# A change to a kernel

A Trainium2 kernel in raw Bass. Each change is traced through the code before it is run; then its result is given, and at the end why.

## The inputs

From the reference program:

~~~python
D_MODEL = 2048
BATCH = 1
SEQ = 512
DEPTH = 1
MLA_V_DIM = 128
MLA_HEADS = (D_MODEL // 2) // MLA_V_DIM
MLA_NOPE_DIM = 128
MLA_ROPE_DIM = 64
MLA_QK_DIM = MLA_NOPE_DIM + MLA_ROPE_DIM
Q_LORA_RANK = 512
KV_LORA_RANK = 512
ROPE_THETA = 10000.0
SWA_HEAD_DIM = 64
SWA_HEADS = (D_MODEL // 2) // SWA_HEAD_DIM
SWA_KV_HEADS = 2
SWA_GROUP = SWA_HEADS // SWA_KV_HEADS
WINDOW = 128
NUM_BUCKETS = 32
MAX_DISTANCE = 128
Q_BLOCK = 128
MIX_WIDTH = MLA_HEADS * MLA_V_DIM + SWA_HEADS * SWA_HEAD_DIM
D_FF = ((-(-8 * D_MODEL // 3)) + 255) // 256 * 256
IN_SIZES = (Q_LORA_RANK, KV_LORA_RANK, MLA_ROPE_DIM,
            SWA_HEADS * SWA_HEAD_DIM, SWA_KV_HEADS * SWA_HEAD_DIM, SWA_KV_HEADS * SWA_HEAD_DIM)
IN_WIDTH = sum(IN_SIZES)
RMS_EPS = 1e-6
NEG_INF = -1e30
kernel_name = "hymba_mla_swa_sink_t5_sandwich"
_drawn_inputs = setup_inputs
def setup_inputs(seed: int = 0) -> dict:
    key = jax.random.key(seed)
    ks = jax.random.split(key, 20)
    f32 = jnp.float32
    def w(k, shape, fan_in):
        return jax.random.normal(k, shape, f32) * fan_in ** -0.5
    def gain(k, shape):
        return 1.0 + 0.05 * jax.random.normal(k, shape, f32)
    x = jax.random.normal(ks[0], (BATCH, SEQ, D_MODEL), f32)
    positions = jnp.broadcast_to(jnp.arange(SEQ, dtype=jnp.int32)[None, :], (BATCH, SEQ))
    return {
        "x": x,
        "positions": positions,
        "g_mix_pre": gain(ks[1], (DEPTH, D_MODEL)),
        "w_in": w(ks[2], (DEPTH, D_MODEL, IN_WIDTH), D_MODEL),
        "g_cq": gain(ks[3], (DEPTH, Q_LORA_RANK)),
        "g_ckv": gain(ks[4], (DEPTH, KV_LORA_RANK)),
        "w_uq": w(ks[5], (DEPTH, Q_LORA_RANK, MLA_HEADS * MLA_QK_DIM), Q_LORA_RANK),
        "w_ukv": w(ks[6], (DEPTH, KV_LORA_RANK, MLA_HEADS * (MLA_NOPE_DIM + MLA_V_DIM)), KV_LORA_RANK),
        "sinks": 0.5 * jax.random.normal(ks[7], (DEPTH, SWA_HEADS), f32),
        "rel_bias": 0.5 * jax.random.normal(ks[8], (NUM_BUCKETS, SWA_HEADS), f32),
        "w_o": w(ks[9], (DEPTH, MIX_WIDTH, D_MODEL), MIX_WIDTH),
        "g_mix_post": gain(ks[10], (DEPTH, D_MODEL)),
        "g_ffn_pre": gain(ks[11], (DEPTH, D_MODEL)),
        "w_gate": w(ks[12], (DEPTH, D_MODEL, D_FF), D_MODEL),
        "w_up": w(ks[13], (DEPTH, D_MODEL, D_FF), D_MODEL),
        "w_down": w(ks[14], (DEPTH, D_FF, D_MODEL), D_FF),
        "g_ffn_post": gain(ks[15], (DEPTH, D_MODEL)),
    }
def setup_inputs(seed=0):
    import zlib
    import numpy as np
    out = dict(_drawn_inputs(seed))
    spreads = {}
    factors = {'sinks': 8.0}
    for name, (base, spread) in spreads.items():
        noise = np.random.default_rng([zlib.crc32(name.encode()), seed]).standard_normal(out[name].shape)
        drawn = base * np.exp(spread * noise) if base else spread * noise
        out[name] = __import__('jax').numpy.asarray(drawn.astype(out[name].dtype))
    for name, factor in factors.items():
        out[name] = (out[name] * factor).astype(out[name].dtype)
    return out
~~~

## The kernel

This version passes the check below. Parts that the changes do not touch are left out, as marked.

~~~python
import math
from contextlib import ExitStack
import numpy as np
import concourse.bass as bass
from concourse import mybir
F32 = mybir.dt.float32
F32R = mybir.dt.float32r
I32 = mybir.dt.int32
ALU = mybir.AluOpType
ACT = mybir.ActivationFunctionType
AX = mybir.AxisListType
P = 128
D = 2048
S = 512
DFF = 5632
TB = S // P
KD = D // P
LORA = 512
KL = LORA // P
# ... lines 20 to 28 left out
EPS = 1e-6
NEG = -1e30
MLA_SCALE = 1.0 / math.sqrt(NOPE + ROPE)
SWA_SCALE = 1.0 / math.sqrt(SWA_DIM)
# ... lines 33 to 45 stand in the diff
Q_OUT = Q_MLA + 2 * PAIRS
# ... lines 47 to 54 left out
PT_W = 512 + 384 + 512
# ... lines 56 to 61 left out
    for _ in range(4):
# ... lines 63 to 69 left out
    half = NUM_BUCKETS // 2
# ... lines 71 to 79 left out
    half = ROPE // 2
    f = np.float32(ROPE_THETA) ** (-np.arange(half, dtype=np.float32) / np.float32(half))
    return np.tile(f.astype(np.float32), P // half)[:, None]
def build(nc, x, positions, g_mix_pre, w_in, g_cq, g_ckv, w_uq, w_ukv, sinks, rel_bias, w_o,
          g_mix_post, g_ffn_pre, w_gate, w_up, w_down, g_ffn_post, buckets, inv_freq, out):
    ctx = ExitStack()
    with ctx:
        base = nc.sbuf_base + 31 & ~31
        def sb(name, kb, shape, dt=F32):
            return nc.alloc_sbuf_tensor_at(name, shape, dt, offset=base + int(kb * 1024))
        def sem(name):
            return ctx.enter_context(nc.semaphore(name))
        assert nc.sbuf_top - base >= int(222.5 * 1024)
# ... lines 93 to 98 stand in the diff
        small = sb("small", 221.5, [P, 112])
        cos_t = sb("cos_t", 50, [P, S])
# ... lines 101 to 109 left out
        gckv, gcq = gains[:, 2 * KD:2 * KD + KL], gains[:, 2 * KD + KL:]
# ... lines 111 to 127 left out
        w_ms, w_y, w_a = (sb(n, 170 + 2 * i, [P, S]) for i, n in enumerate(("w_ms", "w_y", "w_a")))
        rcol0 = sb("rcol0", 176, [P, TB, P])
# ... lines 130 to 147 stand in the diff
        bias_t = [sb(f"bias{b}", kb, [P, 4, 256]) for b, kb in enumerate((206, 154))]
        sp = [sb(f"sp{b}", kb, [P, 4, 256]) for b, kb in enumerate((210, 214, 186, 190))]
        qn = [sb("qn_hi", 70, [P, 2, S], F32R), sb("qn_lo", 74, [P, 2, S], F32R)]
# ... lines 151 to 155 left out
        t_sb = sb("t_sb", 206, [P, S])
        t_a = sb("t_a", 208, [P, S])
# ... lines 158 to 164 stand in the diff
        mixt = [sb(f"mixt{kg}", kb, [P, 2, 2, 4, 256], F32R) for kg, kb in enumerate((150, 166, 134, 118))]
# ... lines 166 to 206 left out
        bank = [pair_[i // 2][:, i % 2, :] for i in range(8)]
# ... lines 208 to 213 left out
        raw_in = [sem(f"raw_in{i}") for i in range(2)]
# ... lines 215 to 232 left out
        sq_added = sem("sq_added")
        s_norm = sem("s_norm")
        hi_ready = sem("hi_ready")
        sumsq_x = sem("sumsq_x")
        root_done = sem("root_done")
        squares = sem("squares")
# ... lines 239 to 243 left out
        s_out = sem("s_out")
        s_low = sem("s_low")
# ... lines 246 to 262 left out
        ukv_hi = sem("ukv_hi")
# ... lines 264 to 286 left out
        lo_ready = sem("lo_ready")
        link_s = sem("link_s")
        brow_ready = sem("brow_ready")
        gain_cols = sem("gain_cols")
        mean_done = sem("mean_done")
        rcol_ready = sem("rcol_ready")
        rrow_ready = sem("rrow_ready")
        act_l = sem("act_l")
        angle_done = sem("angle_done")
        taken = sem("taken")
        normed = sem("normed")
        q_lo = sem("q_lo")
        s_max = sem("s_max")
# ... lines 300 to 302 left out
        r_in = sem("r_in")
        r_done = sem("r_done")
# ... lines 305 to 319 left out
        used = sem("used")
        sumsq_c = sem("sumsq_c")
# ... lines 322 to 324 left out
        s_pv = sem("s_pv")
        m_proj = sem("m_proj")
        r_swap = sem("r_swap")
# ... lines 328 to 342 left out
            return t[:, :].rearrange("p (k n) -> p k n", k=KD)
# ... lines 344 to 351 stand in the diff
                return [(whi[slot][:, :], o_raw[(q - Q_OUT) % 3][:, :], wlo[slot][:, :])]
            if q == Q_KR:
# ... lines 354 to 360 left out
            for c0, w, a in ((0, NOPE, 0), (NOPE, ROPE, 2 * NOPE)):
                hi, lo = (k4(t, 384)[:, :, a:a + 2 * w].rearrange("p k (h n) -> p k h n", h=2)
                          for t in (whi[slot], low_part(q)))
                out_.append((hi, src[:, :, :, c0:c0 + w], lo))
            return out_
# ... lines 366 to 376 stand in the diff
        N_PAIRS = N_KR + PER_PAIR * PAIRS
        N_MIX = N_PAIRS + KD
        N_KG2 = N_PAIRS - 1 + 4
        N_ROTATED = N_KR + PER_PAIR * (PAIRS - 1) + 7
        UNITS = 16
        HALF_PANELS = {2: (0, 0), 4: (1, 0), 8: (0, 1), 12: (1, 1)}
        def split_hi(q, slot):
            if q >= Q_OUT:
                nc.scalar.wait_ge(o_in[(q - Q_OUT) % 3], 16 * ((q - Q_OUT) // 3 + 1))
            else:
                nc.scalar.wait_ge(raw_in[slot], q * 8 if slot == 0 else (q - 1) * 8 + 16)
# ... lines 388 to 394 left out
        def split_lo(q, slot):
            nc.vector.wait_ge(hi_ready, q + 1)
            for hi, src, dst in split_parts(q, slot):
                last = nc.vector.tensor_tensor(dst, src, f(hi), ALU.subtract)
            last.then_inc(lo_ready, 1)
# ... lines 400 to 411 left out
            return bank[3 if h % 2 and h < MLA_HEADS - 1 else 7]
# ... lines 413 to 424 stand in the diff
            half, g, j = i // 16, i // 8 % 2, i % 8
# ... lines 426 to 448 left out
        PLAIN = 7 * (ITERS - 1)
        FORMS = PLAIN + 4
        PLAIN_BLOCKS = ((0, 0, 0), (1, 0, 1), (2, 1, 0), (3, 1, 1))
# ... lines 452 to 520 left out
        LOADS = {}
# ... lines 522 to 747 left out
        def _(pool):
# ... lines 749 to 760 left out
            for b in range(2):
# ... lines 762 to 791 stand in the diff
                                    base=0, pattern=[[-1, P]], channel_multiplier=1).then_inc(made_m, 1)
            for t in mp:
                nc.gpsimd.memset(t[:, 2, 384:512], 0.0).then_inc(made_m, 1)
            for p in range(1, PAIRS):
                pool.wait_ge(r_in, p + 1)
                swap_halves(t_b, t_sb)
            def add_t2_to_b11(half):
                s1, s2, _ = slots(0)
                pool.wait_ge(u_lo, unit_no(0, 0, 2 * half + 1) + 1)
                pool.wait_ge(g_sum, half + 3)
                nc.gpsimd.dma_start(w_slot[s1][half][:, :, :], w_slot[s2][half][:, :, :],
                                    accum_op=ALU.add).then_inc(t3_in[half], 16)
# ... lines 804 to 806 left out
        def _(act):
            def copy_hi(dst, src, scale=None):
                if scale is None:
                    nc.scalar.activation(dst, src, ACT.Copy).then_inc(act_h, 1)
                else:
                    nc.scalar.activation(dst, src, ACT.Copy, scale=scale).then_inc(act_h, 1)
# ... lines 813 to 872 left out
            def transposed_out(u):
                if u >= 2:
                    act.wait_ge(s_pv, u - 1)
                for kb, h in halves(u):
# ... lines 877 to 896 stand in the diff
                    for hd in range(4):
# ... lines 898 to 912 stand in the diff
                    load_band(0)
                if q == Q_SQ + 1:
                    load_band(1)
                for s in panel_windows(q):
# ... lines 917 to 960 stand in the diff
            def exponentials(h):
# ... lines 962 to 967 left out
            def transposed_hi(h):
                if h >= 2:
                    act.wait_ge(m_pv, h - 1)
                for i, (o, w) in enumerate(PT_PARTS):
                    act.wait_ge(m_t, 3 * h + i + 1)
                    nc.scalar.activation(mpt[h % 2][0][:, o:o + w], bank[4 + i][:, 0:w],
                                         ACT.Copy).then_inc(m_hi, 1)
            def head_out(h):
                act.wait_ge(m_pv, h + 1)
                nc.scalar.activation(mix_m[:, h, :], value_bank(h), ACT.Copy).then_inc(m_out, 1)
# ... lines 978 to 989 left out
# ... lines 990 to 995 stand in the diff
                    act.wait_ge(m_pv, 2 * p)
                copy_from(m_proj, proj + 5, vn[0][:, 0:2, :], bank[2].rearrange("p (t n) -> p t n", t=2))
                for hh in range(2):
                    copy_from(r_done, p + 2, qr[hh][64 * hh:64 * hh + 64, :], t_a[64 * hh:64 * hh + 64, :])
                if p == PAIRS - 1:
                    act.wait_ge(s_out, UNITS)
# ... lines 1002 to 1011 left out
                else:
# ... lines 1013 to 1018 stand in the diff
# ... lines 1019 to 1293 left out
        def _(dve):
# ... lines 1295 to 1299 left out
            def sub_lo(dst, src, hi):
                lows[0] += 1
                dve.wait_ge(act_h, lows[0])
                nc.vector.tensor_tensor(dst, src, f(hi), ALU.subtract).then_inc(act_l, 1)
# ... lines 1304 to 1357 left out
            def angles():
                for c in two_pi_pieces():
                    link(nc.vector.scalar_tensor_tensor(out=ang[:, :], in0=kh[:, :], scalar=-2048.0 * c,
                                                        in1=ang[:, :], op0=ALU.mult, op1=ALU.add))
                    link(nc.vector.scalar_tensor_tensor(out=ang[:, :], in0=kk[:, :], scalar=-c, in1=ang[:, :],
# ... lines 1363 to 1380 stand in the diff
                    rows, other = slice(64 * e, 64 * e + 64), slice(64 - 64 * e, 128 - 64 * e)
# ... lines 1382 to 1385 left out
            def value_add(u):
                gh, _, n, _ = unit(u)
                dve.wait_ge(s_low, u + 1)
                for e in range(2):
                    high, low = (t[0:64, 256 * e:256 * e + 256].rearrange("p (c n) -> p c n", c=2)
                                 for t in (bank[7], pv_low))
                    c0 = 2 * (gh % 2)
                    last = nc.vector.tensor_tensor(mix_s[gh // 2][64 * e:64 * e + 64, c0:c0 + 2, P * n:P * n + P],
                                                   high, low, ALU.add)
                last.then_inc(s_out, 1)
            def reciprocal_of(u):
                dve.wait_ge(s_exp, u + 1)
# ... lines 1398 to 1405 stand in the diff
                    if n == 0:
                        dve.wait_ge(band_in[gh % 2], 16 * (gh // 2 + 1))
# ... lines 1408 to 1414 stand in the diff
                    link(last)
                    heads = slice(4 * gh, 4 * gh + 4)
                    nc.vector.scalar_tensor_tensor(out=stat(s, NEGM), in0=stat(s, MAXI), scalar=-SWA_SCALE,
                                                   in1=sink_neg[:, heads], op0=ALU.mult,
                                                   op1=ALU.min).then_inc(s_max, 1)
                    dve.wait_ge(s_max, s + 1)
                    nc.vector.tensor_tensor(stat(s, SINKN), stat(s, NEGM), sink[:, heads],
                                            ALU.add).then_inc(s_sink, 1)
                if 1 <= s < UNITS + 1:
                    reciprocal_of(s - 1)
                if 3 <= s < UNITS + 3:
                    u = s - 3
                    for kb, h in halves(u):
# ... lines 1428 to 1448 stand in the diff
                    nc.vector.tensor_tensor(kraw[64:128, :], kraw[0:64, :], kr_low[0:64, :], ALU.add)
                    nc.vector.tensor_tensor(kraw[0:64, :], kraw[0:64, :], kr_low[0:64, :],
                                            ALU.add).then_inc(taken, 1)
                elif what == "sk":
                    for i in range(4):
                        g, e = i // 2, i % 2
                        last = take(skd[64 * e:64 * e + 64, g, :], slice(64 * g, 64 * g + 64))
                    last.then_inc(taken, 1)
# ... lines 1457 to 1465 stand in the diff
                if q == 2:
                    angles()
                if q == 3:
# ... lines 1469 to 1497 stand in the diff
                if h >= 2:
                    dve.wait_ge(m_t, 3 * (h - 1))
                for i in range(TB):
                    w = P * (i + 1)
                    dve.wait_ge(m_qk, 4 * h + i + 1)
                    nc.vector.tensor_tensor_reduce(
                        mp[h % 2][:, i, 0:w], bank[i][:, 0:w], tri[:, 384 - P * i:512], 1.0, -3e38,
                        ALU.add, ALU.max, stat(h, MAXI)[:, i:i + 1]).then_inc(m_max, 1)
                dve.wait_ge(m_max, 4 * h + 4)
                nc.vector.tensor_scalar(stat(h, NEGM), stat(h, MAXI), -MLA_SCALE, None,
                                        ALU.mult).then_inc(m_neg, 1)
            def probabilities(h):
                dve.wait_ge(m_exp, 4 * h + 4)
                link(nc.vector.reciprocal(stat(h, RECI), stat(h, TOTAL)))
                for i in range(TB):
                    blk = mp[h % 2][:, i, 0:P * (i + 1)]
                    nc.vector.tensor_scalar(blk, blk, stat(h, RECI)[:, i:i + 1], None,
                                            ALU.mult).then_inc(m_norm, 1)
            def transposed_lo(h):
                for i, (o, w) in enumerate(PT_PARTS):
# ... lines 1518 to 1538 stand in the diff
                sub_lo(kn[1][:, 1, :], bank[1], kn[0][:, 1, :])
                sub_lo(vn[1][:, 0:2, :], bank[2].rearrange("p (t n) -> p t n", t=2), vn[0][:, 0:2, :])
# ... lines 1541 to 1967 left out
        def _(pe):
# ... lines 1969 to 1987 left out
            def first_panels(q, k):
                hi, lo = k16(whi[q]), k16(wlo[q])
# ... lines 1990 to 2027 left out
            for k in range(8, KD):
# ... lines 2029 to 2050 stand in the diff
                    last.then_inc(s_qk, 1)
                if 3 <= s < UNITS + 3:
                    u = s - 3
                    if u == 0:
                        pe.wait_ge(taken, Q_SQ + 1)
                    pe.wait_ge(s_norm, u + 1)
                    for kb, h in halves(u):
                        if h >= 3:
                            pe.wait_ge(s_lo, h - 2)
                        for cc in range(2):
                            for e in range(2):
                                o = P * (2 * e + cc)
                                last = nc.tensor.transpose(half_bank(h)[:, o:o + P],
                                                           sp[u % 4][:, 2 * cc + e, P * kb:P * kb + P], ident[:, :])
                        last.then_inc(s_t, 1)
                if s >= 4:
                    u = s - 4
                    gh, g, n, lo = unit(u)
                    if u >= 1:
                        pe.wait_ge(s_out, u)
                    parts = [(kb, h, i) for kb, h in halves(u) for i in range(2)]
                    for m, (kb, h, i) in enumerate(parts):
                        pe.wait_ge(s_lo, h + 1)
                        last = nc.tensor.matmul(bank[7], sv_parts[:, n - 1 + kb, g, :], spt[u % 2][i][:, kb, :],
                                                start=m == 0, stop=m == len(parts) - 1)
                    last.then_inc(s_pv, 1)
            pe.wait_ge(gain_cols, 2)
            for q in range(2, N_IN):
# ... lines 2079 to 2084 stand in the diff
                        nc.tensor.matmul(in_bank(q), hi[:, k, :], act_hi0[:, k, :], start=k == 0, stop=False)
                        last = nc.tensor.matmul(in_bank(q), hi[:, k, :], act_lo0[:, k, :], start=False,
                                                stop=k == KD - 1)
# ... lines 2088 to 2102 stand in the diff
            def rotary_queries(p):
                q = Q_MLA + 2 * p
                pe.wait_ge(lo_ready, q + 1)
                if p:
                    pe.wait_ge(m_max, 4 * (2 * p - 1) + 1)
                hi, lo = k4(whi[q % 2], 384), k4(low_part(q), 384)
                for k in range(KL):
                    r = [w[:, k, 2 * NOPE:384] for w in (hi, lo)]
                    last = three(bank[0], r, (cq[0][:, k, :], cq[1][:, k, :]), k == 0, k == KL - 1)
                last.then_inc(m_proj, 1)
            def queries(p, hh):
# ... lines 2114 to 2119 stand in the diff
                    last = three(bank[1 + hh], (hi[:, k, c0:c0 + P], lo[:, k, c0:c0 + P]),
                                 (cq[0][:, k, :], cq[1][:, k, :]), k == 0, k == KL - 1)
                last.then_inc((m_proj, used)[hh], 1)
            def keys_of(p, hh):
                hi, lo = k4(whi[Q_UKV % 2]), k4(low_part(Q_UKV + 2 * p))
# ... lines 2125 to 2128 left out
                last.then_inc(m_proj, 1)
            def values_of(p, t, b):
                hi, lo = k4(whi[Q_UKV % 2]), k4(low_part(Q_UKV + 2 * p))
# ... lines 2132 to 2135 left out
                if t % 2:
                    last.then_inc((m_proj, used)[t // 2], 1)
            def scores(h):
                p, hh = h // 2, h % 2
                done = N_KR + PER_PAIR * p
                for i in (range(TB) if hh else (0, 1, 3, 2)):
                    if hh:
                        pe.wait_ge(m_max, 4 * (h - 1) + i + 1)
                    elif i < 3:
# ... lines 2145 to 2150 stand in the diff
                pe.wait_ge(act_l, done + 7)
# ... lines 2152 to 2170 left out
            def values(h):
                p, hh = h // 2, h % 2
# ... lines 2173 to 2182 left out
            def out_product(i, k, t):
                half, g, j, cb, kg = o_panel(i)
                q = Q_OUT + i
                hi, lo = k4(whi[q % 2]), k4(wlo[q % 2])
                if i < 8 and j % 2 == 0 and t == 0:
                    pe.wait_ge(act_l, N_KG2 - 3 + k if i == 0 else N_PAIRS + 2 * j + k + 1)
# ... lines 2189 to 2195 left out
            def out_products(i):
                for n, t in ([(k, t) for k in range(4) for t in range(2)] if i % 8 < 6
                             else [(k, t) for t in range(2) for k in range(4)]):
                    last = out_product(i, n, t)
# ... lines 2200 to 2221 stand in the diff
                    pe.wait_ge(m_out, 2 * p - 1)
                else:
                    pe.wait_ge(s_out, UNITS)
# ... lines 2225 to 2231 left out
                else:
                    pe.wait_ge(lo_ready, Q_OUT + 1)
# ... lines 2234 to 2390 left out
~~~

## The check

Each version is built for the chip and then run in the instruction-level simulator with its race detector on. The run must end, and the outputs must be finite and agree with the reference within bounds. A version can fail by a data race, a semaphore race, a deadlock, NaN or inf, wrong values, a read of memory that it has not written, or a refusal by the build. The simulator fills memory that was never written with NaN and refuses most reads of bytes that still belong to an earlier tile. The race detector takes semaphore waits and drains, with what follows from them, as order. Queue order serves between TensorE's matmuls and transposes, except in the row-tile case below; on another engine it does not order a compute instruction's write after an earlier compute instruction's read, whatever the distance. It also counts as data races, when nothing orders them, two engines on one PSUM bank and 32-partition quadrant, reads included; two matmuls from different row tiles of one tiling mode into one bank and quadrant; and two Pool instructions in which different Q7 cores both read or both write the same 16 partitions, the cores being counted from each operand's start partition. A wait on an engine's compute instruction covers its earlier compute instructions. Most reads of SBUF or PSUM bytes last written under another tensor's name are refused, padding included.

## Change 1, to the kernel above

~~~diff
--- before.py
+++ after.py
@@ -33,13 +33,15 @@
 C_Q, C_KV, C_KR, C_SQ = 0, 512, 1024, 1088
 C_SK = C_SQ + SWA_HEADS * SWA_DIM
 C_SV = C_SK + 128
-IN_PANELS = ([("ckv", j, C_KV + P * j) for j in range(KL)] + [("cq", j, C_Q + P * j) for j in range(KL)]
-             + [("kr", 0, C_KR), ("sk", 0, C_SK), ("sv", 0, C_SV)]
-             + [("sq", j, C_SQ + P * j) for j in range(8)])
+IN_PANELS = ([("cq", j, C_Q + P * j) for j in range(KL)] + [("sk", 0, C_SK), ("sv", 0, C_SV)]
+             + [("sq", j, C_SQ + P * j) for j in range(8)]
+             + [("ckv", j, C_KV + P * j) for j in range(KL)] + [("kr", 0, C_KR)])
 N_IN = len(IN_PANELS)
 Q_KR = [what for what, _, _ in IN_PANELS].index("kr")
 Q_SQ = [what for what, _, _ in IN_PANELS].index("sq")
 Q_UNITS = Q_SQ + 2
+Q_CKV = [what for what, _, _ in IN_PANELS].index("ckv")
+LATENT_AT = (KL, Q_KR)
 PAIRS = MLA_HEADS // 2
 Q_MLA = N_IN
 Q_UKV = Q_MLA + 1
@@ -93,6 +95,7 @@
         raw = [sb(f"raw{i}", 8 * i, [P, 2048]) for i in range(2)]
         whi = [sb(f"whi{i}", 16 + 8 * i, [P, 2048], F32R) for i in range(2)]
         wlo = [sb(f"wlo{i}", 32 + 8 * i, [P, 2048], F32R) for i in range(2)]
+        wlo_ckv = sb("wlo_ckv", 178, [P, 2048], F32R)
         wlo_raw = [sb(f"wlo_raw{i}", 8 * i, [P, 2048], F32R) for i in range(2)]
         ident = sb("ident", 220, [P, P])
         ones = sb("ones", 221, [P, P])
@@ -130,18 +133,19 @@
         rrow0 = sb("rrow0", 160, [P, S])
         ckv = [sb("ckv_hi", 118, [P, KL, S], F32R), sb("ckv_lo", 126, [P, KL, S], F32R)]
         cq = [sb("cq_hi", 134, [P, KL, S], F32R), sb("cq_lo", 142, [P, KL, S], F32R)]
-        craw = [sb("craw_kv", 150, [P, KL, S]), sb("craw_q", 162, [P, KL, S])]
+        craw = [sb("craw_q", 142, [P, KL, S]), sb("craw_kv", 126, [P, KL, S])]
+        latent = (cq, ckv)
         skd = sb("skd", 150, [P, 2, S])
         svt = sb("svt", 154, [P, S])
         kraw = sb("kraw", 158, [P, S])
         kr_low = sb("kr_low", 156, [P, S])
         sqt = sb("sqt", 176, [P, S])
-        sq_sum = sb("sq_sum", 204, [P, S])
+        sq_sum = [sb("sq_sum_q", 204, [P, S]), sb("sq_sum_kv", 150, [P, S])]
         sq = [sb(f"sq{i}", 150 + 2 * i, [P, S]) for i in range(2)]
         sq_parts = [sb(f"sq_parts{i}", 162 + 8 * i, [P, 4, S], F32R) for i in range(2)]
         sk_parts = [sb("sk_hi", 178, [P, 2, S], F32R), sb("sk_lo", 182, [P, 2, S], F32R)]
         sv_parts = sb("sv_parts", 194, [P, TB, 2, P], F32R)
-        mix_s = [sb("mix_s0", 198, [P, 4, S]), sb("mix_s1", 102, [P, 4, S])]
+        mix_s = [sb("mix_s0", 198, [P, 4, S]), sb("mix_s1", 162, [P, 4, S])]
         pv_low = sb("pv_low", 48, [P, 512])
         spt = [[sb(f"spt{b}_hi", 32 + 8 * b, [P, 2, 512], F32R), sb(f"spt{b}_lo", 36 + 8 * b, [P, 2, 512], F32R)]
                for b in range(2)]
@@ -158,7 +162,7 @@
         t_b = sb("t_b", 210, [P, S])
         kr_a = sb("kr_a", 174, [P, S])
         kr_b = sb("kr_b", 176, [P, S])
-        mpt = [[sb("mpt0_hi", 110, [P, PT_W], F32R), sb("mpt0_lo", 162, [P, PT_W], F32R)],
+        mpt = [[sb("mpt0_hi", 110, [P, PT_W], F32R), sb("mpt0_lo", 102, [P, PT_W], F32R)],
                [sb("mpt1_hi", 186, [P, PT_W], F32R), sb("mpt1_lo", 191.5, [P, PT_W], F32R)]]
         kr = [sb("kr_hi", 218, [P, S], F32R), sb("kr_lo", 158, [P, S], F32R)]
         mp = [sb(f"mp{b}", 170 + 8 * b, [P, TB, S]) for b in range(2)]
@@ -344,8 +348,10 @@
         def k4(t, n=512):
             return t[:, 0:4 * n].rearrange("p (k n) -> p k n", k=4)
         def in_place(q):
-            return Q_SQ + 1 <= q <= Q_UKV
+            return Q_SQ + 1 <= q <= Q_UKV and q not in (Q_KR, Q_KR - 1)
         def low_part(q):
+            if q == Q_KR - 1:
+                return wlo_ckv
             return wlo_raw[q % 2] if in_place(q) else wlo[q % 2]
         def split_parts(q, slot):
             if q >= Q_OUT:
@@ -366,11 +372,10 @@
         def f(ap):
             return ap.bitcast(F32)
         N_H0 = KD
-        N_CKV = N_H0 + KL
-        N_CQ = N_CKV + KL
-        N_SK = N_CQ + 1
-        N_SV = N_SK + 2
-        N_KR = N_SV
+        N_CQ = N_H0 + KL
+        N_SV = N_CQ + 2
+        N_CKV = N_SV + KL
+        N_KR = N_CKV + 1
         PER_PAIR = 8
         PROJ = 5
         PT_PARTS = ((0, 512), (512, 384), (896, 512))
@@ -413,12 +418,18 @@
         def mix_chunk(c):
             return mix_m[:, c, :] if c < 8 else mix_s[c // 4 - 2][:, c % 4, :]
         def in_bank(q):
-            return bank[7 if q == 1 else (0, 1, 5)[q % 3] if q <= Q_SQ else q % 2]
+            return bank[7 if q == 1 else (0, 1, 5)[q % 3] if q <= Q_SQ else 3 if q == Q_KR else q % 2]
+        def latent_bank(n):
+            return bank[2 - n]
         def panel_windows(q):
-            return (2 * (q - Q_UNITS), 2 * (q - Q_UNITS) + 1) if q >= Q_UNITS else ()
-        FIRST_LATE = 2 * (N_IN - Q_UNITS)
-        def score_bank(s, hd):
-            return bank[(2 if s < FIRST_LATE else s % 2 * 2) + hd // 2]
+            if q < Q_UNITS:
+                return ()
+            return (UNITS + q - Q_KR + 3,) if q >= Q_KR - 1 else (2 * (q - Q_UNITS), 2 * (q - Q_UNITS) + 1)
+        def windows_at(q, k):
+            at_k = (12,) if q == Q_KR else (6, 12)
+            return [s for s, k_ in zip(panel_windows(q), at_k) if k_ == k]
+        def score_bank(hd):
+            return bank[2 + hd // 2]
         def chunk_bank(c):
             return bank[1 + c % CHUNK_BANKS]
         def o_panel(i):
@@ -762,30 +773,38 @@
                 pool.wait_ge(made, 5 + b)
                 make(nc.gpsimd.memset(turn[64 * b:64 * b + 32, :], -1.0))
             pool.wait_ge(made, 7)
-            for latent in range(2):
-                for j in range(1, KL):
-                    pool.wait_ge(squares, KL * latent + j + 1)
-                    if j > 1:
-                        pool.wait_ge(sq_added, (KL - 1) * latent + j - 1)
-                    nc.gpsimd.tensor_tensor(sq_sum[:, :], sq_sum[:, :], sqt[:, :], ALU.add).then_inc(sq_added, 1)
-            pool.wait_ge(sumsq_c, 2)
+            def add_squares(n, j):
+                pool.wait_ge(squares, KL * n + j + 1)
+                if j > 1:
+                    pool.wait_ge(sq_added, (KL - 1) * n + j - 1)
+                nc.gpsimd.tensor_tensor(sq_sum[n][:, :], sq_sum[n][:, :], sqt[:, :], ALU.add).then_inc(sq_added, 1)
+            for j in range(1, KL):
+                add_squares(0, j)
+            pool.wait_ge(sumsq_c, 1)
             def swap_halves(dst, src):
                 for b in range(4):
                     to = b + 1 - 2 * (b % 2)
                     nc.gpsimd.dma_start(dst[32 * to:32 * to + 32, :],
                                         src[32 * b:32 * b + 32, :]).then_inc(r_swap, 16)
-            pool.wait_ge(taken, Q_KR + 1)
-            swap_halves(kr_b, kraw)
             for u in range(UNITS):
+                if u == UNITS - 1:
+                    add_squares(1, 1)
                 lo = unit(u)[3]
                 pool.wait_ge(s_reci, u + 1)
                 blk = sp[u % 4][:, :, lo:256]
                 nc.gpsimd.tensor_tensor(blk, blk, stat(u, RECI).unsqueeze(2).broadcast_to([P, 4, 256 - lo]),
                                         ALU.mult).then_inc(s_norm, 1)
+            add_squares(1, 2)
+            add_squares(1, 3)
+            pool.wait_ge(sumsq_c, 2)
+            pool.wait_ge(taken, Q_KR + 1)
+            swap_halves(kr_b, kraw)
             pool.wait_ge(r_in, 1)
+            pool.wait_ge(r_swap, 64)
             swap_halves(t_b, t_sb)
             pool.wait_ge(s_out, UNITS)
             pool.wait_ge(used, N_IN)
+            pool.wait_ge(r_done, 1)
             nc.gpsimd.memset(tri[:, :], 0.0).then_inc(made_m, 1)
             pool.wait_ge(made_m, 1)
             nc.gpsimd.affine_select(out=tri[:, 384:512], in_=tri[:, 384:512], compare_op=ALU.is_ge, fill=NEG,
@@ -877,20 +896,14 @@
                     act.wait_ge(s_t, h + 1)
                     nc.scalar.activation(spt[u % 2][0][:, kb, :], half_bank(h), ACT.Copy).then_inc(s_hi, 1)
             def window(s):
-                def value_out():
-                    if s >= 4:
-                        u = s - 4
-                        act.wait_ge(s_pv, u + 1)
-                        if u:
-                            act.wait_ge(s_out, u)
-                        nc.scalar.activation(pv_low[0:64, :], bank[7][64:128, :], ACT.Copy).then_inc(s_low, 1)
                 if 3 <= s < UNITS + 3:
                     transposed_out(s - 3)
-                if s == UNITS + 1:
-                    act.wait_ge(raw_in[Q_UKV % 2], 8 * Q_UKV)
-                    act.wait_ge(used, Q_UKV - 1)
-                    nc.scalar.activation(whi[Q_UKV % 2][:, 0:1024], raw[Q_UKV % 2][:, 0:1024],
-                                         ACT.Copy).then_inc(ukv_hi, 1)
+                if s >= 4:
+                    u = s - 4
+                    act.wait_ge(s_pv, u + 1)
+                    if u:
+                        act.wait_ge(s_out, u)
+                    nc.scalar.activation(pv_low[0:64, :], bank[7][64:128, :], ACT.Copy).then_inc(s_low, 1)
                 if s < UNITS:
                     gh, _, n, lo = unit(s)
                     act.wait_ge(s_max, s + 1)
@@ -898,15 +911,26 @@
                         nc.scalar.activation(sp[s % 4][:, hd, lo:256], sp[s % 4][:, hd, lo:256], ACT.Exp,
                                              bias=stat(s, NEGM)[:, hd:hd + 1], scale=SWA_SCALE,
                                              accum_out=stat(s, TOTAL)[:, hd:hd + 1])
-                        if hd == 1:
-                            value_out()
                     act.wait_ge(s_sink, s + 1)
                     nc.scalar.activation(stat(s, SINKE), stat(s, SINKN), ACT.Exp).then_inc(s_exp, 1)
                     if n == 3 and gh + 2 < 4:
                         load_band(gh + 2)
-                else:
-                    value_out()
-            for q in range(N_IN):
+            def latent_square(q):
+                what, j, _ = IN_PANELS[q]
+                n = ("cq", "ckv").index(what)
+                act.wait_ge(taken, q + 1)
+                if j > 1:
+                    act.wait_ge(sq_added, (KL - 1) * n + j - 1)
+                nc.scalar.activation((sqt if j else sq_sum[n])[:, :], craw[n][:, j, :],
+                                     ACT.Square).then_inc(squares, 1)
+            def latent_root(n):
+                act.wait_ge(mean_done, n + 2)
+                nc.scalar.activation(w_y[:, :], w_ms[:, :], ACT.Sqrt).then_inc(root_done, 1)
+            def latent_hi(n):
+                for i in range(KL):
+                    act.wait_ge(normed, KL * n + i + 1)
+                    copy_hi(latent[n][0][:, i, :], craw[n][:, i, :])
+            for q in range(Q_KR):
                 what, j, _ = IN_PANELS[q]
                 if q == Q_SQ:
                     act.wait_ge(rows_out, 16)
@@ -917,44 +941,35 @@
                     window(s)
                 if what == "sq":
                     split_queries_hi(j)
-                if 0 < q < N_IN - 1:
+                if what == "ckv" and q < Q_KR - 1:
+                    latent_square(q)
+                if q > 0:
                     split_hi(q + 2, q % 2)
-                if what in ("ckv", "cq"):
-                    act.wait_ge(taken, q + 1)
-                    n = q // KL
-                    if j == 0 and n:
-                        act.wait_ge(sumsq_c, n)
-                    if j > 1:
-                        act.wait_ge(sq_added, (KL - 1) * n + j - 1)
-                    nc.scalar.activation((sqt if j else sq_sum)[:, :], craw[n][:, j, :],
-                                         ACT.Square).then_inc(squares, 1)
+                if what == "cq" or q == Q_KR - 1:
+                    latent_square(q)
                 if q == 2:
                     act.wait_ge(angle_done, 1)
                     act.wait_ge(made, 7)
                     nc.scalar.activation(sin_t[:, :], ang[:, :], ACT.Sin, scale=turn).then_inc(sines, 1)
                     nc.scalar.activation(kk[:, :], ang[:, :], ACT.Sin, scale=0.5).then_inc(sines, 1)
-                if q in (KL, 2 * KL):
-                    n = q // KL - 1
-                    act.wait_ge(mean_done, n + 2)
-                    nc.scalar.activation(w_y[:, :], w_ms[:, :], ACT.Sqrt).then_inc(root_done, 1)
-                    for i in range(KL):
-                        act.wait_ge(normed, KL * n + i + 1)
-                        copy_hi((ckv, cq)[n][0][:, i, :], craw[n][:, i, :])
+                if q == LATENT_AT[0]:
+                    latent_root(0)
+                    latent_hi(0)
                 if what == "sk":
                     act.wait_ge(taken, q + 1)
                     copy_hi(sk_parts[0][:, :, :], skd[:, :, :])
-                if what == "sv":
-                    act.wait_ge(r_done, 1)
-                    copy_hi(kr[0][:, :], kraw[:, :])
-                if q == N_IN - 8:
+                if q == Q_SQ:
                     act.wait_ge(sv_t, 1)
                     copy_hi(sv_parts[:, :, :, 0:64], bank[4].rearrange("p (b g d) -> p b g d", b=TB, g=2))
+            latent_root(1)
+            window(UNITS + 3)
+            latent_hi(1)
             act.wait_ge(used, N_IN)
-            for s in range(FIRST_LATE, UNITS + 4):
-                window(s)
-                if s == UNITS + 2:
-                    nc.scalar.activation(whi[Q_UKV % 2][:, 1024:2048], raw[Q_UKV % 2][:, 1024:2048],
-                                         ACT.Copy).then_inc(hi_ready, 1)
+            act.wait_ge(raw_in[Q_UKV % 2], 8 * Q_UKV)
+            for half in range(2):
+                a = slice(1024 * half, 1024 * half + 1024)
+                nc.scalar.activation(whi[Q_UKV % 2][:, a], raw[Q_UKV % 2][:, a],
+                                     ACT.Copy).then_inc((ukv_hi, hi_ready)[half], 1)
             def copy_from(waited, value, dst, b):
                 act.wait_ge(waited, value)
                 copy_hi(dst, b)
@@ -990,6 +1005,8 @@
             for p in range(PAIRS):
                 q, proj = Q_MLA + 2 * p, PROJ * p
                 split_hi(q + 2, q % 2)
+                if p == 0:
+                    copy_from(r_done, 1, kr[0][:, :], kraw[:, :])
                 copy_from(m_proj, proj + 3, kn[0][:, 0, :], bank[0])
                 copy_from(m_proj, proj + 4, kn[0][:, 1, :], bank[1])
                 if p:
@@ -1013,6 +1030,7 @@
                     mix_hi(3)
                     split_hi(Q_OUT + 2, Q_OUT % 2)
                     act.wait_ge(m_out, 4)
+                    act.wait_ge(act_l, N_PAIRS + 8)
                     mix_hi(0)
                     split_hi(Q_OUT + 3, (Q_OUT + 1) % 2)
                 head_out(2 * p + 1)
@@ -1363,18 +1381,20 @@
                                                         op0=ALU.mult, op1=ALU.add))
                 nc.vector.tensor_scalar(ang[:, :], ang[:, :], 3.1415925, -3.1415925, ALU.min,
                                         ALU.max).then_inc(angle_done, 1)
+            def latent_mean(n):
+                dve.wait_ge(sumsq_c, n + 1)
+                nc.vector.tensor_scalar(w_ms[:, :], latent_bank(n), 1.0 / LORA, EPS, ALU.mult,
+                                        ALU.add).then_inc(mean_done, 1)
             def latent_norm(n):
-                dve.wait_ge(sumsq_c, n + 1)
-                nc.vector.tensor_scalar(w_ms[:, :], bank[2 + n], 1.0 / LORA, EPS, ALU.mult,
-                                        ALU.add).then_inc(mean_done, 1)
                 dve.wait_ge(root_done, n + 2)
                 link(inverse_root(w_ms[:, :], w_y[:, :], w_y[:, :], w_a[:, :], w_a[:, :], w_y[:, :]))
                 for i in range(KL):
                     nc.vector.scalar_tensor_tensor(out=craw[n][:, i, :], in0=craw[n][:, i, :],
-                                                   scalar=(gckv, gcq)[n][:, i:i + 1], in1=w_y[:, :],
+                                                   scalar=(gcq, gckv)[n][:, i:i + 1], in1=w_y[:, :],
                                                    op0=ALU.mult, op1=ALU.mult).then_inc(normed, 1)
+            def latent_lo(n):
                 for i in range(KL):
-                    sub_lo((ckv, cq)[n][1][:, i, :], craw[n][:, i, :], (ckv, cq)[n][0][:, i, :])
+                    sub_lo(latent[n][1][:, i, :], craw[n][:, i, :], latent[n][0][:, i, :])
             def split_queries_lo(j):
                 dve.wait_ge(q_hi, j + 1)
                 for e in range(2):
@@ -1398,8 +1418,6 @@
                 link(nc.vector.tensor_tensor(stat(u, MAXI), stat(u, TOTAL), stat(u, SINKE), ALU.add))
                 nc.vector.reciprocal(stat(u, RECI), stat(u, MAXI)).then_inc(s_reci, 1)
             def window(s):
-                if s >= 5:
-                    value_add(s - 5)
                 if s < UNITS:
                     gh, _, n, lo = unit(s)
                     dve.wait_ge(s_qk, s + 1)
@@ -1408,7 +1426,7 @@
                     if s >= 4:
                         dve.wait_ge(s_t, halves(s - 4)[-1][1] + 1)
                     for hd in range(4):
-                        scores = score_bank(s, hd).rearrange("p (e k) -> p e k", e=2)[:, hd % 2, lo:256]
+                        scores = score_bank(hd).rearrange("p (e k) -> p e k", e=2)[:, hd % 2, lo:256]
                         last = nc.vector.tensor_tensor_reduce(
                             sp[s % 4][:, hd, lo:256], scores, bias_t[gh % 2][:, hd, lo:256], 1.0, -3e38,
                             ALU.add, ALU.max, stat(s, MAXI)[:, hd:hd + 1])
@@ -1428,21 +1446,46 @@
                         dve.wait_ge(s_hi, h + 1)
                         nc.vector.tensor_tensor(spt[u % 2][1][:, kb, :], half_bank(h),
                                                 f(spt[u % 2][0][:, kb, :]), ALU.subtract).then_inc(s_lo, 1)
+                if s >= 4:
+                    value_add(s - 4)
             def rotate(src, n, a, b, dst):
                 link(nc.vector.tensor_tensor(a[:, :], src, cos_t[:, :], ALU.mult))
                 dve.wait_ge(r_swap, 64 * (n + 1))
                 link(nc.vector.tensor_tensor(b[:, :], b[:, :], sin_t[:, :], ALU.mult))
                 nc.vector.tensor_tensor(dst[:, :], a[:, :], b[:, :], ALU.add).then_inc(r_done, 1)
+            def first_values_lo(half):
+                dve.wait_ge(*((ukv_hi, 1), (hi_ready, Q_UKV + 1))[half])
+                slot, a = Q_UKV % 2, slice(1024 * half, 1024 * half + 1024)
+                nc.vector.tensor_tensor(low_part(Q_UKV)[:, a], raw[slot][:, a], f(whi[slot][:, a]),
+                                        ALU.subtract).then_inc((ukv_hi, lo_ready)[half], 1)
+            def rotary_in(p):
+                dve.wait_ge(m_proj, PROJ * p + 1)
+                nc.vector.tensor_copy(t_sb[:, :], bank[0]).then_inc(r_in, 1)
+            def queries_lo(hh):
+                sub_lo(qn[1][:, hh, :], bank[1 + hh], qn[0][:, hh, :])
             for q in range(N_IN):
                 what, j, _ = IN_PANELS[q]
                 b = in_bank(q)
-                for s in panel_windows(q):
+                if q == Q_KR:
+                    split_lo(Q_MLA, Q_MLA % 2)
+                    latent_mean(1)
+                    latent_norm(1)
+                for i, s in enumerate(panel_windows(q)):
                     window(s)
+                    if i == 0 and q < Q_KR:
+                        split_lo(q + 1, (q + 1) % 2)
+                if q == Q_KR:
+                    latent_lo(1)
+                    first_values_lo(0)
+                    first_values_lo(1)
+                    rotary_in(0)
+                    queries_lo(0)
+                    queries_lo(1)
                 def take(dst, rows=slice(0, P)):
                     return nc.vector.tensor_tensor(dst, b[rows, :], rrow0[rows, :], ALU.mult)
                 dve.wait_ge(used, q + 1)
                 if what in ("ckv", "cq"):
-                    take(craw[q // KL][:, j, :]).then_inc(taken, 1)
+                    take(craw[("cq", "ckv").index(what)][:, j, :]).then_inc(taken, 1)
                 elif what == "kr":
                     link(take(kr_low[0:64, :], slice(64, 128)))
                     link(take(kraw[0:64, :], slice(0, 64)))
@@ -1457,9 +1500,11 @@
                 elif what == "sv":
                     take(svt[:, :]).then_inc(taken, 1)
                 else:
+                    if j == 0:
+                        dve.wait_ge(act_l, N_CQ + 1)
                     take(sq[j % 2][:, :]).then_inc(taken, 1)
                     split_queries_lo(j)
-                if 0 < q < N_IN - 1:
+                if 0 < q < Q_UNITS - 1:
                     split_lo(q + 2, q % 2)
                 if q == 1:
                     turns()
@@ -1469,29 +1514,15 @@
                     dve.wait_ge(sines, 2)
                     link(nc.vector.tensor_tensor(kk[:, :], kk[:, :], kk[:, :], ALU.mult))
                     link(nc.vector.tensor_scalar(cos_t[:, :], kk[:, :], -2.0, 1.0, ALU.mult, ALU.add))
-                if q in (KL, 2 * KL):
-                    latent_norm(q // KL - 1)
+                if q == LATENT_AT[0]:
+                    latent_mean(0)
+                    latent_norm(0)
+                    latent_lo(0)
                 if what == "sk":
                     sub_lo(sk_parts[1][:, :, :], skd[:, :, :], sk_parts[0][:, :, :])
-                if what == "sv":
-                    rotate(kraw[:, :], 0, kr_a, kr_b, kraw)
-                    sub_lo(kr[1][:, :], kraw[:, :], kr[0][:, :])
-                if q == N_IN - 8:
+                if q == Q_SQ:
                     sub_lo(sv_parts[:, :, :, 64:128], bank[4].rearrange("p (b g d) -> p b g d", b=TB, g=2),
                            sv_parts[:, :, :, 0:64])
-            def first_values_lo(half):
-                slot, a = Q_UKV % 2, slice(1024 * half, 1024 * half + 1024)
-                nc.vector.tensor_tensor(low_part(Q_UKV)[:, a], raw[slot][:, a], f(whi[slot][:, a]),
-                                        ALU.subtract).then_inc((ukv_hi, lo_ready)[half], 1)
-            for s in range(FIRST_LATE, UNITS + 4):
-                window(s)
-                if s == UNITS + 1:
-                    dve.wait_ge(ukv_hi, 1)
-                    first_values_lo(0)
-                if s == UNITS + 2:
-                    dve.wait_ge(hi_ready, Q_UKV + 1)
-                    first_values_lo(1)
-            value_add(UNITS - 1)
             def maxima(h):
                 if h == 0:
                     dve.wait_ge(made_m, 4)
@@ -1518,21 +1549,17 @@
                     dve.wait_ge(m_hi, 3 * h + i + 1)
                     nc.vector.tensor_tensor(mpt[h % 2][1][:, o:o + w], bank[4 + i][:, 0:w],
                                             f(mpt[h % 2][0][:, o:o + w]), ALU.subtract).then_inc(m_lo, 1)
-            def rotary_in(p):
-                dve.wait_ge(m_proj, PROJ * p + 1)
-                nc.vector.tensor_copy(t_sb[:, :], bank[0]).then_inc(r_in, 1)
-            def queries_lo(hh):
-                sub_lo(qn[1][:, hh, :], bank[1 + hh], qn[0][:, hh, :])
             def mix_lo(kg):
                 for k in range(4):
                     sub_lo(mixt[kg][:, :, 1, k, :], mix_chunk(4 * kg + k).rearrange("p (h n) -> p h n", h=2),
                            mixt[kg][:, :, 0, k, :])
-            rotary_in(0)
-            queries_lo(0)
-            queries_lo(1)
             for p in range(PAIRS):
                 q = Q_MLA + 2 * p
                 split_lo(q + 2, q % 2)
+                if p == 0:
+                    dve.wait_ge(taken, N_IN)
+                    rotate(kraw[:, :], 0, kr_a, kr_b, kraw)
+                    sub_lo(kr[1][:, :], kraw[:, :], kr[0][:, :])
                 sub_lo(kn[1][:, 0, :], bank[0], kn[0][:, 0, :])
                 dve.wait_ge(r_in, p + 1)
                 rotate(t_sb[:, :], p + 1, t_a, t_b, t_a)
@@ -2029,22 +2056,23 @@
                 first_panels(1, k)
             def latent_sum(n):
                 pe.wait_ge(sq_added, (KL - 1) * (n + 1))
-                nc.tensor.matmul(bank[2 + n], ones[:, :], sq_sum[:, :], start=True, stop=True).then_inc(sumsq_c, 1)
+                if n:
+                    pe.wait_ge(taken, Q_KR)
+                nc.tensor.matmul(latent_bank(n), ones[:, :], sq_sum[n][:, :], start=True,
+                                 stop=True).then_inc(sumsq_c, 1)
             def window(s):
                 if s < UNITS:
                     gh, g, n, lo = unit(s)
                     if n == 0:
                         pe.wait_ge(q_lo, 2 * gh + 2)
                     if s == 0:
-                        pe.wait_ge(mean_done, 3)
+                        pe.wait_ge(mean_done, 2)
                         pe.wait_ge(act_l, N_SV)
-                    if s == FIRST_LATE:
-                        pe.wait_ge(taken, N_IN)
-                    elif s:
-                        pe.wait_ge(s_max, s if s < FIRST_LATE else s - 1)
+                    else:
+                        pe.wait_ge(s_max, s)
                     keys = slice(P * n - P + lo, P * n + P)
                     for hd in range(4):
-                        dst = score_bank(s, hd).rearrange("p (e k) -> p e k", e=2)[:, hd % 2, lo:256]
+                        dst = score_bank(hd).rearrange("p (e k) -> p e k", e=2)[:, hd % 2, lo:256]
                         q_both = sq_parts[gh % 2][:, hd, P * n:P * n + P]
                         nc.tensor.matmul(dst, q_both, sk_parts[0][:, g, keys], start=True, stop=False)
                         last = nc.tensor.matmul(dst, q_both, sk_parts[1][:, g, keys], start=False, stop=True)
@@ -2079,6 +2107,8 @@
                 pe.wait_ge(lo_ready, q + 1)
                 if q >= 3:
                     pe.wait_ge(taken, q - 2 if q <= Q_SQ else q - 1)
+                if q == Q_KR:
+                    pe.wait_ge(s_max, UNITS)
                 hi, lo = k16(whi[q % 2]), k16(low_part(q))
                 for k in range(KD):
                     if q == Q_KR:
@@ -2088,15 +2118,17 @@
                     else:
                         last = three(in_bank(q), (hi[:, k, :], lo[:, k, :]), (act_hi0[:, k, :], act_lo0[:, k, :]),
                                      k == 0, k == KD - 1)
-                    if q >= Q_UNITS and k in (7, 13):
-                        window(panel_windows(q)[k // 13])
+                    for s in windows_at(q, k):
+                        window(s)
+                    if q == Q_KR and k == 6:
+                        latent_sum(1)
                     if q == 2 and k == 7:
                         norm_row(rcol0, 1)
                 last.then_inc(used, 1)
-                if q in (KL, 2 * KL):
-                    latent_sum(q // KL - 1)
-                if q == N_IN - 8:
-                    pe.wait_ge(taken, N_IN - 8)
+                if q == LATENT_AT[0]:
+                    latent_sum(0)
+                if q == Q_SQ:
+                    pe.wait_ge(taken, Q_SQ)
                     for t in range(TB):
                         last = nc.tensor.transpose(bank[4][:, P * t:P * t + P], svt[:, P * t:P * t + P], ident[:, :])
                     last.then_inc(sv_t, 1)
@@ -2114,6 +2146,8 @@
                 q = Q_MLA + 2 * p
                 if p:
                     pe.wait_ge(m_max, 4 * (2 * p - 1) + 2 + hh)
+                elif hh == 0:
+                    pe.wait_ge(mean_done, 3)
                 hi, lo = k4(whi[q % 2], 384), k4(low_part(q), 384)
                 for k in range(KL):
                     c0 = NOPE * hh
@@ -2145,6 +2179,8 @@
                         pe.wait_ge(act_l, done + 3 + i)
                     elif h:
                         pe.wait_ge(m_out, h)
+                    else:
+                        pe.wait_ge(taken, N_IN)
                     w = max(256, P * (i + 1))
                     three(bank[i][:, 0:w], [qn[m][:, hh, P * i:P * i + P] for m in range(2)],
                           [kn[m][:, hh, 0:w] for m in range(2)], True, False)
@@ -2200,22 +2236,18 @@
                     if i % 8 >= 6 and (n, t) == (3, 0):
                         last.then_inc(o_bank, 1)
                 last.then_inc(used, 1)
-            for s in range(FIRST_LATE, UNITS + 4):
-                if s == UNITS + 1:
-                    pe.wait_ge(s_max, UNITS)
-                    rotary_queries(0)
-                if s == UNITS + 2:
-                    queries(0, 0)
-                if s == UNITS + 3:
-                    queries(0, 1)
-                window(s)
+            rotary_queries(0)
+            queries(0, 0)
+            queries(0, 1)
             for p in range(PAIRS):
+                queries_split = N_KR + PER_PAIR * p if p else N_CKV
+                pe.wait_ge(act_l, queries_split)
                 pe.wait_ge(lo_ready, Q_MLA + 2 * p + 2)
                 pe.wait_ge(r_in, p + 1)
                 keys_of(p, 0)
-                pe.wait_ge(act_l, N_KR + PER_PAIR * p + 1)
+                pe.wait_ge(act_l, queries_split + 1)
                 keys_of(p, 1)
-                pe.wait_ge(act_l, N_KR + PER_PAIR * p + 2)
+                pe.wait_ge(act_l, queries_split + 2)
                 values_of(p, 0, bank[2])
                 values_of(p, 1, bank[2])
                 if p:
~~~

### Trace

1. Hunks in order.
- Panel order: cq 0-3, sk 4, sv 5, sq 6-13, ckv 14-17, kr 18. So N_IN=19, Q_SQ=6, Q_UNITS=8, Q_KR=18, Q_MLA=19, Q_UKV=20.
- Addresses: wlo_ckv 178-186 KiB, craw_q 142, craw_kv 126, sq_sum_kv 150, mix_s1 162, mpt0_lo 102.
- in_place and low_part for panels 17 and 18; act_l marks N_CQ=20, N_SV=22, N_CKV=26, N_KR=27.
- Banks: kr in 3, latent sums in 2 and 1, scores always in 2 and 3. Windows 0-17 go with q=8..16, 18 with q=17, 19 with q=18.
- Pool: latent-1 sums around unit 15, kr swap late, waits on r_swap 64 and r_done 1.
- ACT: latent and window order, late kr copy, wait on `N_PAIRS + 8`.
- DVE: value_add at the window's end, split_lo(q+1) between windows, pair-0 work before the kr take.
- PE: latent_sum(1) inside panel 18, new bank waits, late window loop removed.

2. Split coverage. ACT q=1..17 gives hi 3..19. DVE q=1..6 gives lo 3..8, q=8..17 gives lo 9..18, and q=18 starts with lo 19. Each once and in order, so `hi_ready, q + 1` and `lo_ready, q + 1` keep their counts. UKV makes both 21, and `pe.wait_ge(lo_ready, Q_MLA + 2 * p + 2)` asks for 21.

3. Does wlo_ckv hit sk_parts (178-186)? It is written by split_lo(17) at DVE q=16, after window(16). Window(15) on DVE waited s_qk 16, so PE's last score read of sk_parts is finished. Ordered. If split_lo(18) uses wlo[0] (32-40), it meets spt[0]; unit 14 is its last user, and DVE window(18) ends in value_add(14), which waits s_low 15, itself behind s_pv 15. Closed as well.

4. sqt at 176-178 lies inside sq_parts[1] (170-178), which units 12-15 read. Does ACT overwrite it too early? j=0 (q=14) writes sq_sum_kv; j=1 (q=15) writes sqt only after `taken, q + 1` = 16. DVE's take of panel 15 follows window(15), which waited s_qk 16. Ordered. w_ms at 170 is rewritten still later, at DVE q=18.

5. sq_sum_kv 150-152 over sq[0]: the last sq[0] user is j=6 at q=12, and ACT waits taken 15. skd to sq[0]: the added `act_l, N_CQ + 1` = 21 is exactly sk's sub_lo. svt under bias1 (154): ACT waits sv_t at q=6 and loads band 1 at q=7. kr_low 156 is written after all bias reads.

6. mix_s1 at 162-170 is sq_parts[0], used by gh 2, units 8-11. First write is value_add(8) in window(12), after `s_qk` 13. Units 12-15 use sq_parts[1]. The former 102 address would have been hit while panels still run; only mpt0_lo now goes there, in the MLA phase. Later mixt[0] (150-166) and mixt[1] (166-182) overlap mix_s1. The new wait is act_l 59+8=67. The out_product marks place kg 2 and kg 3 within those counts, so chunks 12-15 are split before mix_hi(0). DVE's mix_lo(0) waits act_h behind that wait. Could this wait deadlock? ACT needs only DVE's mix_lo(3), whose hi half ACT has already issued. head_out(7) follows the block and needs head 7's transposes, so those ACT copies must precede. DVE's exact order there is left out; no printed line makes a cycle.

7. craw and lo parts now share bytes: `sub_lo(latent[n][1][:, i, :], craw[n][:, i, :], ...)` reads and writes the same addresses element by element. ACT's read of craw precedes by act_h, and the normalised write precedes ACT by normed. Row i touches no other row.

8. First trips. PE q=8, k=6, window(0): q_lo 2 from j=1 at q=7; mean_done 2 from latent_mean(0) at q=4; act_l 22 = 16+4+1+1, the last at q=6. All come before. At k=12, window(1) waits s_max 1, which DVE window(0) gives. Middle: window(8) at q=12 asks q_lo 6, from j=5 at q=11. Window(12) at q=14 asks q_lo 8, from q=13.

9. Value path: PE window(s) waits s_out s-4, given by value_add(s-5) at the end of DVE window(s-1). ACT does transposed_out, then value out, before its exponentials; DVE needs those exponentials only in the next window. No cycle. Window(19): s_out 15 from window(18), s_lo from window(18).

10. Second latent. ACT squares become 5,6,7,8. Pool at u=15 waits squares 6 (ACT q=15), then makes s_norm 16 for PE window(18) at q=17. ACT square 16 waits sq_added 4, square 17 waits 5. Pool supplies both without needing later squares. latent_sum(1) waits sq_added 6 and taken 18 (DVE q=17). DVE q=18 waits sumsq_c 2, and panel 18 needs only lo 19 in count, taken 17 and s_max 16. ACT's latent_root(1), window(19), latent_hi(1) matches DVE's mean, norm, window(19), lo. No wait is turned round.

11. Banks. Panels 16, 17, 18 are in 0, 1, 3. rotary_queries(0) writes bank 0 after taken 17. latent_sum(1) writes 1 after taken 18. queries(0,0) writes 1 after mean_done 3. queries(0,1) writes 2 after s_max 16. scores(0), i=3 writes 3 after `taken, N_IN`. Bank reuse in panels 3-7 also holds: q=5 in bank 5 waits taken 3, q=6 in bank 0 waits taken 4.

12. act_l order: ckv 23-26, queries 27 and 28, kr 29, kn0 30. keys_of(0,0) waits 26, keys_of(0,1) 27 (bank 1 free), values 28 (bank 2 free). scores(0) waits done+3=30, so kr is complete. ACT copies kr after split_hi(21), before kn, matching DVE's sequence, provided the left-out query copies stay before the pair loop.

13. queries_lo writes qn_lo (74) before DVE's own `used` 19 wait. Does it race PE's activation reads in that region? It waits act_h 27, and ACT copied only after `act.wait_ge(used, N_IN)`. Covered transitively.

14. Rotation: Pool waits `r_swap, 64` before issuing t_b's swap, so DVE's 64 can be met only by kr's four DMAs; the Trainium skill's DMA page warns that two DMAs in flight on one semaphore blur a count. kr_b at 176 follows sumsq_c 2, hence the last sqt read. The mp[0] memset at 175.5-176 lies in kr_a; `r_done, 1` covers its read. r_done 1 needs kr's take, not Pool's memset.

15. Weighing: every new overlap found meets an ordering line, and no cycle shows. The riskiest new access is mix_s1 under mixt[0] and mixt[1], closed by `act.wait_ge(act_l, N_PAIRS + 8)`; next is sqt in sq_parts[1], closed by taken 16. Left-out loads and addresses keep some doubt. The forecast is a pass.

Verdict before the run: it passes the check (chance of passing: 80 in 100).

### Result

The version passed the check. It also gave the right result on a Trainium2 chip.

## Why change 1 passed

A near version failed with a data race:

~~~text
RaceCondition: Single-core race (core 0)
READ(kraw_91) without proper synchronization with prior op WRITE(kraw_91) which is DVE instruction #399, but this READ is only synchronized with DVE instructions through #397.
Prior Instruction I-4625 : DVE TensorTensor out=[dt.float32@kraw_91_set:[[512, 64], [1, 512]]] in=[dt.float32@kraw_91_set:[[512, 64], [1, 512]], dt.float32@kr_low_92_set:[[512, 64], [1, 512]]] op=AluOpType.add  update:S[taken]++1
Current Instruction I-4629 : DVE TensorTensor out=[dt.float32@kr_a_129_set:[[512, 128], [1, 512]]] in=[dt.float32@kraw_91_set:[[512, 128], [1, 512]], dt.float32@cos_t_61_set:[[512, 128], [1, 512]]] op=AluOpType.mult  update:S[link_s]++1
~~~

From that version to this one:

~~~diff
--- before.py
+++ after.py
@@ -801,4 +801,5 @@
             swap_halves(kr_b, kraw)
             pool.wait_ge(r_in, 1)
+            pool.wait_ge(r_swap, 64)
             swap_halves(t_b, t_sb)
             pool.wait_ge(s_out, UNITS)
@@ -1557,4 +1558,5 @@
                 split_lo(q + 2, q % 2)
                 if p == 0:
+                    dve.wait_ge(taken, N_IN)
                     rotate(kraw[:, :], 0, kr_a, kr_b, kraw)
                     sub_lo(kr[1][:, :], kraw[:, :], kr[0][:, :])
~~~

The easiest place to break is the moved kr rotation. The last two adds of the kr take write `kraw`, and the second carries `.then_inc(taken, 1)`, which makes `taken` 19. In pair 0, DVE then runs `split_lo(q + 2, q % 2)` and `rotate(kraw[:, :], 0, kr_a, kr_b, kraw)`. The first multiply of `rotate` reads `kraw` before the function reaches its own `r_swap` wait. `dve.wait_ge(taken, N_IN)`, with N_IN = 19, orders that read.

The near version lacked this line. Its message names exactly the pair: the add with `S[taken]++1`, DVE #399, and the multiply into `kr_a`, synchronized only through #397. The deciding rule, from the message and the check, is that DVE queue order alone does not order this read after the write. The Trainium skill's Vector engine page also says that the DRAIN does not make a same-engine read-after-write safe.

In the old order the rotation came at "sv". The sk `sub_lo` before it waited for an ACT copy that had waited `taken` 10, above kr's 9.

The second differing line, Pool's `pool.wait_ge(r_swap, 64)`, keeps the four `t_b` DMAs from helping to meet DVE's wait for 64. The message says nothing of it, and a version missing only that line was not run.

The trace in hindsight. The forecast was right. Step 14 came nearest: it closed the `r_swap` count and the memset over `kr_a`, but never asked what orders DVE's own read of `kraw` after the kr adds. That is the fault of the near version, so the reasons for the pass were incomplete. Step 12 used "so kr is complete" for PE's scores only, and step 11 cited `taken, N_IN` for PE's bank 3 only.

The result settles the doubts in step 6 on the left-out DVE order around `mix_lo`, and in step 12 on the left-out query copies. Step 6 also guessed at what lies at the former 102 address, which the printed lines do not show.

To carry over. When a block on the Vector engine is moved closer to the writes it reads, find the semaphore wait that covers the last of those writes before the block's first read. Waits that stood between them in the old order may no longer do so.
